# A change to a kernel

A Trainium2 kernel in raw Bass. Each change is traced through the code before it is run; then its result is given, and at the end why.

## The inputs

From the reference program:

~~~python
D_MODEL = 1024
BATCH = 1
SEQ = 256
DEPTH = 2
HEAD_DIM = 64
MOBA_HEADS = 8
SB_HEADS = 8
MOBA_WIDTH = MOBA_HEADS * HEAD_DIM
SB_WIDTH = SB_HEADS * HEAD_DIM
ATTN_IN = 3 * (MOBA_WIDTH + SB_WIDTH)
ATTN_OUT = MOBA_WIDTH + SB_WIDTH
MOBA_BLOCK = 256
MOBA_TOPK = 3
MOBA_Q_CHUNK = 32
SB_Q_BLOCK = 128
ROPE_THETA = 500000.0
ROPE_DIMS = HEAD_DIM // 4
GDN_HEADS = 8
GDN_HEAD_DIM = 128
GDN_WIDTH = GDN_HEADS * GDN_HEAD_DIM
GDN_IN = 4 * GDN_WIDTH + 2 * GDN_HEADS
GDN_CONV = 4
GDN_CHUNK = 64
FFN_HIDDEN = -(-8 * D_MODEL // (3 * 256)) * 256
N_EVEN = (DEPTH + 1) // 2
N_ODD = DEPTH // 2
EPS = 1e-6
CTX_LEN = 256
GRID_W = 64
D_FF = 2816
N_MOD = 9
D_MIX = 1024
F_GROUPS = 4
F_GROUP_DIM = 64
F_W = F_GROUPS * F_GROUP_DIM
CONV_HEADS = 4
CONV_HEAD_DIM = 64
CONV_W = CONV_HEADS * CONV_HEAD_DIM
CONV_K = 3
MLA_HEADS = 8
QK_NOPE = 64
QK_ROPE = 32
V_DIM = 64
Q_LORA = 384
KV_LORA = 256
MLA_OUT = MLA_HEADS * V_DIM
ROPE_BASE = 10000.0
AXIS_ROPE = QK_ROPE // 2
Q_BLOCK = 128
def setup_inputs(seed=0):
    out = dict(first_inputs(seed))
    for name, value in second_inputs(seed + 1).items():
        if name != "x":
            out[name + "_2"] = value
    return out
def setup_inputs(seed=0):
    import zlib
    import numpy as np
    out = dict(_drawn_inputs(seed))
    spreads = {}
    factors = {'norm_mix_g': 2.749,
     'gdn_norm_g': 4.95,
     'ctx_2': 3.817,
     'ffn1_norm_2': 8.0,
     'mix_norm_2': 5.676,
     'q_norm_2': 38.927,
     'kv_norm_2': 41.057,
     'ffn2_norm_2': 42.153,
     'final_norm_2': 8.129}
    for name, (base, spread) in spreads.items():
        noise = np.random.default_rng([zlib.crc32(name.encode()), seed]).standard_normal(out[name].shape)
        drawn = base * np.exp(spread * noise) if base else spread * noise
        out[name] = jnp.asarray(drawn.astype(out[name].dtype))
    for name, factor in factors.items():
        out[name] = (out[name] * factor).astype(out[name].dtype)
    return out
~~~

## The kernel

This version passes the check below. Parts that the changes do not touch are left out, as marked.

~~~python
from contextlib import ExitStack
import numpy as np
import concourse.bass as bass
from concourse import mybir
F32 = mybir.dt.float32
F32R = mybir.dt.float32r
I32 = mybir.dt.int32
ACT = mybir.ActivationFunctionType
ALU = mybir.AluOpType
AX_X = mybir.AxisListType.X
P = 128
D = 1024
KD = D // P
# ... lines 14 to 23 left out
MLA_SCALE = float(MLA_QK) ** -0.5
F_DIM = 64
ROPE_THETA = 500000.0
MOD1, MOD2 = 6, 9
RING = 4
AHEAD = 3
# ... lines 30 to 36 stand in the diff
def constants():
    p = np.arange(P)[:, None]
    f = np.arange(P)[None, :]
    c = {}
    c["ident"] = (p == f) * 1.0
    c["ones"] = np.ones((P, P))
# ... lines 43 to 90 left out
    at, cols = {}, []
    for name, a in c.items():
        at[name] = (sum(x.shape[1] for x in cols), a.shape[1])
# ... lines 94 to 96 left out
VECTOR_TILES = (
    (("ada_b", 96), ("c", 8), ("c_2", 8), ("c_ctx_2", 8)),
    (("b_mod_2", 72), ("norm_mix_g", 16), ("norm_ffn_g", 16), ("final_norm_g", 8), ("gdn_norm_g", 1)),
    (("b_mod_2'", 72), ("ffn1_norm_2", 16), ("mix_norm_2", 16), ("ffn2_norm_2", 16), ("final_norm_2", 8)),
# ... lines 101 to 103 left out
    at = {}
    for n, rows in enumerate(VECTOR_TILES):
# ... lines 106 to 127 left out
    st = [("setup",), ("modulation", "first", 0, FIRST_UNITS)]
# ... lines 129 to 156 left out
    for layer in range(2):
# ... lines 158 to 175 left out
def number(stages):
    g = h_blocks = a_blocks = units = norms = subs = silus = sqs = ssqs = 0
    slot_dmas = [0] * RING
    tiles = []
    conv = 0
    for i, s in enumerate(stages):
        if isinstance(s, Linear):
# ... lines 183 to 189 left out
            for j in range(s.n):
# ... lines 191 to 193 left out
                tiles.append((s, j))
# ... lines 195 to 209 left out
        elif s[0] == "modulation":
# ... lines 211 to 235 left out
    return tiles
def build(nc, dram, out, stages):
    tiles = number(stages)
    table, const_at = constants()
    vec_at = vector_columns()
    with ExitStack() as stack:
        def sb(name, shape, dt=F32):
            return stack.enter_context(nc.sbuf_tensor(name, shape, dt))
        def sem(name):
            return stack.enter_context(nc.semaphore(name))
        SLOT = KD * P
        raw = sb("raw", [P, RING, SLOT])
        w_hi = sb("w_hi", [P, RING, SLOT], F32R)
        w_lo = sb("w_lo", [P, RING, SLOT], F32R)
        x = sb("x", [P, KD, 2 * T])
        h_hi = sb("h_hi", [P, KD, 2 * T], F32R)
        h_lo = sb("h_lo", [P, KD, 2 * T], F32R)
        ada_raw = sb("ada_raw", [P, 2, 2, HALF])
        ada_acc = sb("ada_acc", [P, 2, HALF])
        mod1 = sb("mod1", [P, 2 * MOD1 * KD])
        mod2 = sb("mod2", [P, 2, 2 * MOD2 * KD])
# ... lines 257 to 262 stand in the diff
        rstd = sb("rstd", [P, 2 * T])
        tmp = sb("tmp", [P, 4, T])
        heads_c = sb("heads_c", [P, 2, HEADS])
        base = nc.sbuf_base
        limit = nc.sbuf_usable_end
        def at(name, kib, shape, dt=F32):
            offset = (base + 63) // 64 * 64 + int(kib * 1024)
            size = int(np.prod(shape[1:])) * 4
            assert offset + size <= limit, (name, offset + size - limit)
            return nc.alloc_sbuf_tensor_at(name, shape, dt, offset=offset)
        a_hi = at("a_hi", 0, [P, KD, 2 * T], F32R)
        a_lo = at("a_lo", 16, [P, KD, 2 * T], F32R)
        silu_g = at("silu_g", 32, [P, 2, 2 * T])
        a_f = at("a_f", 36, [P, 2, 2 * T])
        x_in = at("x_in", 0, [P, 2, D])
        ctx_in = at("ctx_in", 8, [P, 2, D])
# ... lines 279 to 285 stand in the diff
        v_tok = at("v_tok", 33, [P, NT, D])
        sc = at("sc", 41, [P, 2, 3 * P])
        scn = at("scn", 44, [P, 2, 3 * P])
        pr = at("pr", 47, [P, 2, 3 * P])
        pt = at("pt", 50, [P, 2, 3 * P])
# ... lines 291 to 324 left out
        p2 = at("p2", 28, [P, 2, 2, 2 * T])
        pt2 = at("pt2", 36, [P, 2, 4, T])
        stat2 = at("stat2", 44, [P, 16, 8])
        ps = stack.enter_context(nc.psum_tensor("ps", [P, 8, 2 * T], F32))
        def const(name, k=None):
# ... lines 330 to 336 stand in the diff
        s_vecT = sem("vectors_transposed")
        s_vec = sem("vector_columns_ready")
        s_zero = sem("vector_rows_cleared")
        s_cond = sem("conditions_ready")
        s_xT = sem("input_block_transposed")
        s_xcopy = sem("input_block_copied")
        s_ang = sem("angles_ready")
        s_rope = sem("rope_tables_ready")
        s_raw = [sem(f"raw_tile_loaded_{k}") for k in range(RING)]
        s_hi = sem("tile_hi_written")
        s_lo = sem("tile_lo_written")
        s_tile = sem("tile_multiplied")
        s_evac = sem("tile_result_taken")
        s_ada_in = [sem(f"modulation_rows_loaded_{k}") for k in range(2)]
        s_ada_use = sem("modulation_rows_used")
        s_ada_T = sem("modulation_sums_transposed")
        s_mod = sem("modulation_columns_written")
        s_silu = sem("silu_done")
        s_ahi = sem("hidden_hi_written")
        s_alo = sem("hidden_lo_written")
        s_sq = sem("residual_squared")
        s_ssq = sem("square_sums_ready")
        s_ssT = sem("square_sums_over_partitions")
        s_rstd = sem("rstd_ready")
        s_nt = sem("normed_block_ready")
        s_nhi = sem("normed_block_hi_written")
        s_h = sem("h_block_written")
        s_conv = sem("conv_tap_added")
        s_outT = sem("output_block_transposed")
        s_outc = sem("output_copied")
        s_out = sem("output_stored")
        act_chain, dve_chain = sem("scalar_step"), sem("vector_step")
        done = {}
        def event(name):
            if name not in done:
                done[name] = sem(name)
            return done[name]
        def w_rows(lin):
            name, layer = lin.weight
            r = dram[name][layer][lin.row0:lin.row0 + lin.kt * P, :]
# ... lines 377 to 393 left out
        def spread(a, n):
            return a.unsqueeze(1).to_broadcast([P, n, a.shape[-1]])
        def tiles_before(st):
            i = next(n for n, s in enumerate(stages) if s is st)
            return sum(s.n for s in stages[:i] if isinstance(s, Linear))
# ... lines 399 to 419 left out
        def attention_tensor(pe, st):
            mm, tr = nc.tensor.matmul, nc.tensor.transpose
            pe.wait_ge(s_evac, tiles_before(st))
            pe.wait_ge(s_mod, units_before(st))
# ... lines 424 to 482 left out
        def attention_scalar(act, st):
            for m in range(4):
                act.wait_ge(event("values_turned"), m + 1)
                dst = v_tok[:, :, 2 * m * P:(2 * m + 2) * P].rearrange("p t (i n) -> p i t n", i=2)
                nc.scalar.copy(dst, ps[:, 4 + m, :].rearrange("p (i t n) -> p i t n", i=2, t=NT)).then_inc(event("v_tok_written"), 1)
# ... lines 488 to 498 left out
            def out_weights(u):
                if u < 8:
                    act.wait_ge(event("middle"), u + 1)
                    nc.scalar.copy(pt[:, u % 2], ps[:, 2 + u % 2, 0:3 * P]).then_inc(event("weights_out"), 1)
# ... lines 503 to 505 left out
            for i in range(18):
# ... lines 507 to 510 left out
                if i >= 3 and i % 2:
                    b = (i - 3) // 2
                    act.wait_ge(event("pair_attended"), b + 1)
                    nc.scalar.copy(h_hi[:, b, 0:T], ps[:, 4 + b % 2, 0:T]).then_inc(event("att_hi"), 1)
# ... lines 515 to 574 left out
        def delta_tensor(pe, st):
            mm, tr = nc.tensor.matmul, nc.tensor.transpose
            pe.wait_ge(s_silu, delta_silus(st))
            pe.wait_ge(s_mod, units_before(st))
# ... lines 579 to 673 left out
        def delta_scalar(act, st):
            A = nc.scalar.activation
            act.wait_ge(s_silu, delta_silus(st))
            act.wait_ge(event("ab_copied"), 1)
            A(gates[:, 3], gates[:, 1], ACT.Sigmoid).then_inc(event("beta_ready"), 1)
# ... lines 679 to 681 left out
            A(gates[:, 2], gates[:, 2], ACT.Ln, bias=1.0).then_inc(event("gate_logs"), 1)
            for j in range(8):
                if j >= 2:
                    act.wait_ge(event("qk_sums"), j - 1)
                A(sq[:, j % 2], blk(2 * j, 2), ACT.Square).then_inc(event("qk_squared"), 1)
# ... lines 687 to 689 left out
            for j in range(8):
                act.wait_ge(event("qk_logs"), j + 1)
                A(qk_r[:, j], qk_r[:, j], ACT.Exp, scale=-0.5).then_inc(event("qk_rstd"), 1)
            act.wait_ge(event("g_cumulated"), 1)
            A(gates[:, 2], gates[:, 1], ACT.Exp)
            A(gates[:, 4], gates[:, 0], ACT.Exp).then_inc(event("gate_exps"), 1)
            for G in range(2):
                for s, gr in ((0, 2 * G), (1, 2 * G + 1)):
                    act.wait_ge(event("decay_logs"), gr + 1)
                    A(q_g[:, s], ps[:, 4 * s, :].rearrange("p (i c n) -> p i c n", i=2, c=2)[:, :, 1, :], ACT.Exp)
                    A(d_e[s], d_c[s], ACT.Exp).then_inc(event("decays"), 1)
                for level in range(7):
                    for s in range(2):
# ... lines 703 to 706 left out
                        nc.scalar.copy(inv_t[:, s], ps[:, s, :].rearrange("p (m n) -> p m n", m=4)).then_inc(event("merge_bx_copied"), 1)
                groups = ((0, 2 * G), (1, 2 * G + 1))
                for s, gr in groups:
                    act.wait_ge(event("delta_out"), gr + 1)
                    A(o_sq[:, s], ps[:, 4 * s, :], ACT.Square).then_inc(event("delta_squared"), 1)
# ... lines 712 to 715 left out
                for s, gr in groups:
                    A(rstd_of(s), rstd_of(s), ACT.Exp, scale=-0.5).then_inc(event("delta_rstd"), 1)
                for s, gr in groups:
                    act.wait_ge(event("delta_gated"), gr + 1)
                    nc.scalar.copy(h_hi[:, 2 * gr:2 * gr + 2, 0:T], o_sq[:, s].rearrange("p (b n) -> p b n", b=2)).then_inc(event("delta_hi"), 1)
# ... lines 721 to 725 left out
        def delta_vector(dve, st):
# ... lines 727 to 743 left out
            flat = lambda n: gates[:, n].rearrange("p c h -> p (c h)")
            link(dve, V.tensor_copy(flat(0), ps[:, 1, 0:16]), "dve")
            V.tensor_tensor(flat(1), ps[:, 1, 16:32], flat(0), ALU.subtract).then_inc(event("g_cumulated"), 1)
# ... lines 747 to 842 left out
        def mixer_tensor(pe, st):
            mm = nc.tensor.matmul
            layer, n_s = st[1], 2 - st[1]
            pe.wait_ge(s_evac, tiles_before(st))
            pe.wait_ge(s_mod, units_before(st))
# ... lines 848 to 875 left out
        def mixer_scalar(act, st):
            layer, n_s = st[1], 2 - st[1]
            b, nb = 4 * mixer_base(st), 2 * mixer_base(st)
            act.wait_ge(s_evac, tiles_before(st))
            def fourier_out(i):
                f, c = i % 2, i // 2
                act.wait_ge(event("fourier_done"), b + i + 1)
                nc.scalar.copy(h_hi[:, f, cols(c)], ps[:, 2 + i % 2, 0:T]).then_inc(event("mixed_hi"), 1)
            for i in range(2 * n_s):
# ... lines 885 to 887 left out
                nc.scalar.copy(fm[:, i % 2], ps[:, i % 2, :].rearrange("p (t n) -> p t n", t=NT)).then_inc(event("fourier_copied"), 1)
# ... lines 889 to 898 left out
            for i in range(2):
                lb = lat_base(st)
                for k, (blk_, dst, c) in enumerate(latent_parts(n_s)[i]):
                    n = lb + (0 if i == 0 else 4) + k
                    act.wait_ge(event("latent_scaled"), n + 1)
                    nc.scalar.copy(lat_hi[:, dst, cols(c)], tmp[:, n % 4]).then_inc(event("latent_hi"), 1)
            for f in range(2):
                act.wait_ge(event("conv_mixed"), nb + f + 1)
                nc.scalar.copy(h_hi[:, 2 + f, 0:n_s * T], cv[:, f, 0:n_s * T]).then_inc(event("conv_hi"), 1)
# ... lines 908 to 912 left out
        def mixer_vector(dve, st):
            V = nc.vector
            layer, n_s = st[1], 2 - st[1]
# ... lines 916 to 976 left out
        def mla_tensor(pe, st):
            mm, tr = nc.tensor.matmul, nc.tensor.transpose
# ... lines 979 to 1031 left out
        def mla_scalar(act, st):
            units, b0, L = mla_units(st), mla_base(st), mixer_base(st)
            for h in range(HEADS):
                act.wait_ge(event("v2_turned"), 8 * L + h + 1)
                v = ps[:, 4 + h % 2, :].rearrange("p (t n) -> p t n", t=4)[:, :, DH:P]
                nc.scalar.copy(v_tok2[:, :, h * DH:(h + 1) * DH], v).then_inc(event("v_tok2_written"), 1)
                nc.scalar.copy(kv[DH:MLA_QK, h, :], proj2[DH:MLA_QK, 13, :]).then_inc(event("keys_whole"), 1)
# ... lines 1039 to 1046 left out
            for i in range(n + 2):
                if i < n:
                    exps(i)
                if 1 <= i < n + 1:
                    nk = units[i - 1][3]
                    act.wait_ge(event("mla_turned"), b0 + i)
                    nc.scalar.copy(pt2[:, (i - 1) % 2, 0:nk // P, 0:P], ps[:, 4, 0:nk].rearrange("p (k n) -> p k n", n=P)).then_inc(event("mla_copied_act"), 1)
                if i >= 3 and i % 2:
                    b = (i - 3) // 2
                    act.wait_ge(event("mla_pair"), b0 // 2 + b + 1)
                    nc.scalar.copy(h_hi[:, 4 + b % 4, cols(b // 4)], ps[:, 6 + b % 2, 0:T]).then_inc(event("mla_hi"), 1)
# ... lines 1058 to 1098 left out
        def lat_blocks(lin):
            i = next(n for n, s in enumerate(stages) if s is lin)
            total = 0
            for s in stages[:i]:
                if not isinstance(s, Linear) and s[0] == "mixer":
                    total += 4 + 3 * (1 if s[1] else 2)
            return total
        block = stack.enter_context(nc.Block())
# ... lines 1107 to 1129 stand in the diff
                sp.dma_start(heads_c[:, 0, :], dram["gdn_a_log"].to_broadcast([P, HEADS])).then_inc(s_rest, 16)
                sp.dma_start(heads_c[:, 1, :], dram["gdn_dt_bias"].to_broadcast([P, HEADS])).then_inc(s_rest, 16)
            def load(lin, j, b):
                g = lin.g0 + (j if b is None else BODY * b + j)
                first = lin.g0 + j
                slot = first % RING
                if not (isinstance(g, int) and g < RING):
                    sp.wait_ge(s_lo, g - RING + 1)
                rows = w_rows(lin)
                dst = raw[:, slot, 0:lin.kt * P].rearrange("p (k n) -> p k n", k=lin.kt)
                for to, col, n in lin.pieces(j, b):
                    src = rows[:, :, bass.ds(col, n)]
                    sp.dma_start(dst[:, :, to:to + n], src).then_inc(s_raw[slot], 16)
            def unit_pair(ada, k, u):
                which, first, unit0 = ada
                name, per = ("ada_w", 2 * MOD1) if which == "first" else ("w_mod_2", 2 * MOD2)
# ... lines 1146 to 1169 stand in the diff
                ada = (st.ada[0], st.ada[1], st.unit0) if st.ada else None
                for j in range(BODY if st.loads is None else st.n):
                    if st.g0 + j >= FIRST_UNITS:
                        load(st, j, None)
                    if pending and j < BODY:
                        unit_pair(pending[0], j, pending[1])
                pending = None
                if st.loads is None:
                    with_unit = min(hosted + 1, st.bodies)
                    over_bodies(sp, st, with_unit, lambda b: [(load(st, k, b), unit_pair(ada, k, b + (st.unit0 - 1))) for k in range(BODY)], 1)
                    over_bodies(sp, st, st.bodies, lambda b: [load(st, k, b) for k in range(BODY)], max(with_unit, 1))
                if hosted and hosted == st.bodies:
                    pending = (ada, st.unit0 + hosted - 1)
            for k in range(BODY if pending else 0):
                unit_pair(pending[0], k, pending[1])
            if any(not isinstance(s, Linear) and s[0] == "norm" and s[1] == "final" for s in stages):
                sp.wait_ge(s_outc, 2)
            sp.dma_start(out[0].rearrange("(t p) d -> p t d", p=P), y_out[:]).then_inc(s_out, 16)
            sp.wait_ge(s_out, 16)
        @block.gpsimd
        def _(pool):
            for st in stages:
                if isinstance(st, Linear):
# ... lines 1193 to 1207 left out
        def _(pe):
            mm, tr = nc.tensor.matmul, nc.tensor.transpose
            def tile(lin, j, b, h_waits):
                g = lin.g0 + (j if b is None else BODY * b + j)
# ... lines 1212 to 1214 left out
                src = lin.more.get("source", "h")
                s0 = lin.more.get("source0", 0)
                hi, lo = {"h": (h_hi, h_lo), "a": (a_hi, a_lo), "lat": (lat_hi, lat_lo)}[src]
                pe.wait_ge(s_lo, g + 1)
                if not (isinstance(g, int) and g < RING):
# ... lines 1220 to 1227 left out
            def unit_sums(lin_ada, unit0, b):
                dual = lin_ada[0] == "second"
                pe.wait_ge(s_ada_use, KD * (unit0 + b + 1))
                if not (isinstance(b, int) and unit0 + b == 0):
                    pe.wait_ge(s_mod, unit0 + b)
                for c in range(2 if dual else 1):
# ... lines 1234 to 1239 stand in the diff
            def waits(lin):
                src = lin.more.get("source", "h")
                if src == "a":
                    return lambda k: (s_alo, lin.a0 - lin.kt + k + 1)
                if src == "lat":
                    total = lat_blocks(lin)
                    return lambda k: (event("lat_written"), total)
                i = next(n for n, s in enumerate(stages) if s is lin)
                prev = stages[i - 1]
                if not isinstance(prev, Linear) and prev[0] == "norm":
# ... lines 1250 to 1252 left out
            def linear(lin):
                w = waits(lin)
                hosted, before = lin.ada[2] if lin.ada else 0, carried(lin)
                def body(b, first=None):
                    for k in range(BODY):
                        if isinstance(b, int):
                            tile(lin, BODY * b + k, None, first if k == 0 else None)
                        else:
                            tile(lin, k, b, None)
                        if k == 0 and not isinstance(b, int):
                            if hosted:
                                unit_sums(lin.ada, lin.unit0 - 1, b)
                        elif k == 0 and 1 <= b <= hosted:
                            unit_sums(lin.ada, lin.unit0 - 1, b)
                        elif k == 0 and b == 0 and before:
                            unit_sums(before.ada, lin.unit0 - 1, 0)
                if lin.loads is None:
# ... lines 1270 to 1275 left out
                    if hosted == lin.bodies and not carries(lin):
                        unit_sums(lin.ada, lin.unit0, hosted - 1)
                else:
                    for j in range(lin.n):
                        tile(lin, j, None, w if j == 0 else None)
            for st in stages:
# ... lines 1282 to 1291 stand in the diff
                            pe.wait_ge(s_xcopy, k - 3)
                        for t in range(2):
# ... lines 1294 to 1305 stand in the diff
                        norm_sums(st[3], at_["ssq"])
                    if st[1] == "final":
                        for k in range(KD):
                            pe.wait_ge(s_nt, at_["subs"] + k + 1)
                            if k >= 4:
                                pe.wait_ge(s_outc, 1)
                            for t in range(2):
                                last = tr(ps[:, 2 * (k // 4) + t, (k % 4) * P:(k % 4 + 1) * P], x[:, k, t * P:(t + 1) * P], ident)
# ... lines 1314 to 1323 left out
        def tile_of(g):
            return tiles[g] if g < len(tiles) else None
        def steps_of(eng, lin, ahead, epilogue, split, after_body, last_of_body=None):
            def straight(j):
                nxt = tile_of(lin.g0 + j + ahead)
                if nxt:
                    split(nxt[0], nxt[1], None)
                k, b = j % BODY, j // BODY
# ... lines 1332 to 1336 left out
                if last_of_body is not None and k == BODY - 1:
                    last_of_body(lin, b)
            loops = lin.bodies - 1 if lin.loads is None and lin.bodies >= 3 else 0
            def body(b):
                for k in range(BODY):
                    split(lin, k + ahead, b)
# ... lines 1343 to 1347 left out
            if loops:
                for j in range(BODY):
                    straight(j)
                over_bodies(eng, lin, loops, body, 1)
            for j in range(loops * BODY, lin.n):
                straight(j)
        def split_index(lin, j, b):
            g = lin.g0 + (j if b is None else BODY * b + j)
            return g, (lin.g0 + j) % RING
        def raw_count(lin, j, b):
            if b is None:
                return 16 * lin.dmas[j]
            return 16 * (lin.dmas[j % BODY] + j // BODY) + 16 * b
        @block.scalar
        def _(act):
            A = nc.scalar.activation
            def split(lin, j, b):
                g, slot = split_index(lin, j, b)
                n = lin.kt * P
                act.wait_ge(s_raw[slot], raw_count(lin, j, b))
                if not (isinstance(g, int) and g < RING):
                    act.wait_ge(s_tile, g - RING + 1)
                nc.scalar.copy(w_hi[:, slot, 0:n], raw[:, slot, 0:n]).then_inc(s_hi, 1)
            def epilogue(lin, j, b):
                g, slot = split_index(lin, j, b)
                n = lin.tokens
                act.wait_ge(s_hi, g + AHEAD + 2 if b is not None else min(g + AHEAD + 2, len(tiles)))
                if lin.kind == "swiglu":
                    if j % 2 == 0:
                        act.wait_ge(s_tile, g + 1)
                        A(silu_g[:, (j // 2) % 2, 0:n], ps[:, slot, 0:n], ACT.Silu).then_inc(s_silu, 1)
                    else:
                        act.wait_ge(s_evac, g + 1)
                        blk_ = j // 2 if b is None else 2 * b + j // 2
                        dst = a_hi[:, blk_, 0:n] if isinstance(blk_, int) else \
                            a_hi[:].rearrange("p k n -> p (k n)")[:, bass.ds(b * (4 * T) + (j // 2) * 2 * T, n)]
                        nc.scalar.copy(dst, a_f[:, (j // 2) % 2, 0:n]).then_inc(s_ahi, 1)
                elif lin.kind == "project":
                    act.wait_ge(s_tile, g + 1)
                    dst = proj[:, j * T:(j + 1) * T] if b is None else proj[:, bass.ds(b * (BODY * T) + j * T, T)]
                    nc.scalar.copy(dst, ps[:, slot, 0:n]).then_inc(s_evac, 1)
                elif lin.kind in ("delta_in", "delta_gate"):
                    act.wait_ge(s_evac, g + 1)
                    t0 = (0 if lin.kind == "delta_in" else 24) + j
                    dst = proj[:, t0 * T:(t0 + 1) * T] if b is None else proj[:, bass.ds(b * (BODY * T) + t0 * T, T)]
                    f = ACT.Silu if t0 < 32 else ACT.Copy
                    A(dst, y_conv[:, j % 2], f).then_inc(s_silu, 1)
                elif lin.kind == "residual" and lin.more["last"]:
                    act.wait_ge(s_evac, g + 1)
                    A(sq[:, j % 2, 0:n], x[:, j, 0:n], ACT.Square).then_inc(s_sq, 1)
            for st in stages:
# ... lines 1399 to 1408 stand in the diff
                        act.wait_ge(s_xcopy, k + 1)
# ... lines 1410 to 1415 stand in the diff
                    mode, which, tokens, a0 = st[1:]
                    act.wait_ge(s_ssT, a0["n"] + 1)
                    link(act, A(rstd[:, 0:tokens], ps[:, NORM_BANK, 0:tokens], ACT.Ln, scale=1.0 / D, bias=const("eps")), "act")
                    A(rstd[:, 0:tokens], rstd[:, 0:tokens], ACT.Exp, scale=-0.5).then_inc(s_rstd, 1)
                    if mode == "mod":
                        i = a0["subs"]
                        for k in range(KD):
                            for c in streams(tokens):
                                act.wait_ge(s_nt, i + 1)
                                A(h_hi[:, k, cols(c)], tmp[:, i % 4], ACT.Identity, bias=coef[:, c, 1, k:k + 1]).then_inc(s_nhi, 1)
                                i += 1
                        if a0["n"] == 0:
                            act.wait_ge(s_ang, 1)
                            A(rope[:, 1, :], ang[:, 0, :], ACT.Sin).then_inc(s_rope, 1)
                            A(rope[:, 0, :], ang[:, 1, :], ACT.Sin, scale=-1.0, bias=const("half_pi")).then_inc(s_rope, 1)
                    if mode == "replace":
                        for k in range(KD):
# ... lines 1433 to 1435 left out
                            A(sq[:, k % 2, 0:T], x[:, k, 0:T], ACT.Square).then_inc(s_sq, 1)
# ... lines 1437 to 1445 left out
        def _(dve):
            V = nc.vector
            def split(lin, j, b):
                g, slot = split_index(lin, j, b)
                n = lin.kt * P
                dve.wait_ge(s_hi, g + 1)
                V.tensor_tensor(w_lo[:, slot, 0:n], raw[:, slot, 0:n], w_hi[:, slot, 0:n].bitcast(F32), ALU.subtract).then_inc(s_lo, 1)
            def mod_columns(which, c, u, n, b=None):
                t = mod1[:] if which == "first" else mod2[:, c]
                return t[:, 4 * u:4 * u + n] if b is None else t[:, bass.ds(b * 4 + 4 * u, n)]
# ... lines 1456 to 1468 stand in the diff
                    row = 2 * k + i
                    for c in range(2 if dual else 1):
                        col = (c + 1 if dual else 0) * KD + row
                        if row:
                            if c == 0:
                                dve.wait_ge(s_ada_use, total * KD + row)
                            last = V.scalar_tensor_tensor(out=ada_acc[:, c], in0=rows[:, i], scalar=cond[:, col:col + 1],
                                                          in1=ada_acc[:, c], op0=ALU.mult, op1=ALU.add)
                        else:
                            last = V.tensor_scalar(ada_acc[:, c], rows[:, i], cond[:, col:col + 1], None, ALU.mult)
                    last.then_inc(s_ada_use, 1)
            def ada_sum(which, first, u_run, b):
                dual = which == "second"
                dve.wait_ge(s_ada_T, u_run + b + 1)
                for c in range(2 if dual else 1):
                    dst = mod_columns(which, c, first, 4, b)
                    last = V.tensor_reduce(dst, ps[:, ADA_A + c, :].rearrange("p (q n) -> p q n", q=4), AX_X, ALU.add)
                last.then_inc(s_mod, 1)
            def after_body(lin, k, b):
                hosted = lin.ada[2] if lin.ada else 0
                known = isinstance(b, int)
                if k == 0:
                    if known and b == 0:
                        before = carried(lin)
                        if before:
                            ada_sum(before.ada[0], before.ada[1] + before.ada[2] - 1, lin.unit0 - 1, 0)
                    elif hosted and (not known or b <= hosted):
                        ada_sum(lin.ada[0], lin.ada[1] - 1, lin.unit0 - 1, b)
                if hosted and (not known or b < hosted):
                    ada_rows(lin.ada[0], k, lin.unit0, b)
            def last_of_body(lin, b):
                if lin.ada and b == lin.bodies - 1 and b < lin.ada[2] and not carries(lin):
                    ada_sum(lin.ada[0], lin.ada[1], lin.unit0, b)
            def angles():
                dve.wait_ge(s_rest, 64)
                link(dve, V.tensor_copy(ang[:, 2, :], pos_i[:]), "dve")
                link(dve, V.tensor_scalar(ang[:, 0, :], ang[:, 2, :], const("freq"), None, ALU.mult), "dve")
                magic = 12582912.0
                link(dve, V.tensor_scalar(ang[:, 1, :], ang[:, 0, :], 1.0 / (2 * np.pi), magic, ALU.mult, ALU.add), "dve")
                link(dve, V.tensor_scalar(ang[:, 1, :], ang[:, 1, :], magic, None, ALU.subtract), "dve")
                c1 = 6.28125
                c2 = float(np.float32(np.round((2 * np.pi - c1) * 2 ** 19) / 2 ** 19))
                c3 = float(np.float32(2 * np.pi - c1 - c2))
                for cc_ in (c1, c2, c3):
                    link(dve, V.scalar_tensor_tensor(out=ang[:, 0, :], in0=ang[:, 1, :], scalar=-cc_, in1=ang[:, 0, :], op0=ALU.mult, op1=ALU.add), "dve")
                link(dve, V.tensor_scalar(ang[:, 0, :], ang[:, 0, :], 3.1415925, -3.1415925, ALU.min, ALU.max), "dve")
                link(dve, V.tensor_scalar(ang[:, 2, :], ang[:, 0, :], -1.0, None, ALU.mult), "dve")
                V.tensor_tensor(ang[:, 1, :], ang[:, 0, :], ang[:, 2, :], ALU.max).then_inc(s_ang, 1)
            def hidden_lo(lin, q, b):
                n, pair = lin.tokens, q if b is None else 2 * b + q
                dve.wait_ge(s_ahi, lin.a0 + pair + 1)
# ... lines 1520 to 1525 left out
            def epilogue(lin, j, b):
# ... lines 1527 to 1530 left out
                dve.wait_ge(s_lo, g + AHEAD + 1 if b is not None else min(g + AHEAD + 1, len(tiles)))
# ... lines 1532 to 1545 left out
                if kind in ("delta_in", "delta_gate"):
# ... lines 1547 to 1553 left out
                    c0 = vec_at["gdn_conv_w"]
                    step = lin.conv0 + 3 * (j if b is None else BODY * b + j)
                    for d in range(4):
                        col = c0 + 24 * (3 - d) + j
                        w = vec[:, col:col + 1] if b is None else vec[:, bass.ds(b * BODY + col, 1)]
# ... lines 1559 to 1564 left out
                elif kind == "residual":
                    which, layer = lin.more["gate"]
# ... lines 1567 to 1589 left out
            def gates_of(lin):
                which, layer = lin.more["gate"]
                stack_, _, i, factor = NORMS[which]
                dve.wait_ge(s_mod, lin.unit0 - (1 if carried(lin) else 0))
                for c in streams(lin.tokens):
                    m, bias = modulation(stack_, layer, i + 2, c)
# ... lines 1596 to 1601 left out
            def modulation(stack_, layer, i, c):
                if stack_ == "first":
                    return mod1[:, (MOD1 * layer + i) * KD:(MOD1 * layer + i + 1) * KD], \
                        vec[:, vec_at["ada_b"] + (MOD1 * layer + i) * KD:][:, 0:KD]
                a = vec_at["b_mod_2'" if layer else "b_mod_2"] + i * KD
                return mod2[:, c, (MOD2 * layer + i) * KD:(MOD2 * layer + i + 1) * KD], vec[:, a:a + KD]
            for st in stages:
                if isinstance(st, Linear):
                    if st.kind == "residual":
                        if st.more["first"]:
                            gates_of(st)
                        if st.more["last"]:
                            def epi(lin, j, b):
                                epilogue(lin, j, b)
                                if j:
                                    squares(lin, j - 1)
                            steps_of(dve, st, AHEAD, epi, split, after_body, last_of_body)
                            squares(st, KD - 1)
# ... lines 1620 to 1638 stand in the diff
                        name, layer = which
                        stack_, gain, i, _ = NORMS[name]
                        dve.wait_ge(s_mod, units_before(st))
                        for c in streams(tokens):
                            m, bias = modulation(stack_, layer, i + 1, c)
                            V.tensor_tensor(coef[:, c, 3], m, bias, ALU.add)
                            m, bias = modulation(stack_, layer, i, c)
                            link(dve, V.tensor_tensor(coef[:, c, 1], m, bias, ALU.add), "dve")
                            g = vec_at[gain] + KD * layer
                            link(dve, V.scalar_tensor_tensor(out=coef[:, c, 0], in0=coef[:, c, 3], scalar=1.0, in1=vec[:, g:g + KD],
                                                             op0=ALU.add, op1=ALU.mult), "dve")
                    dve.wait_ge(s_rstd, a0["n"] + 1)
                    if mode == "mod":
                        parts = [(k, c) for k in range(KD) for c in streams(tokens)]
                        i0 = a0["subs"]
# ... lines 1654 to 1658 left out
                        for m, (k, c) in enumerate(parts):
                            if m >= 4:
                                dve.wait_ge(s_h, a0["h"] + m - 3)
                            V.scalar_tensor_tensor(out=tmp[:, (i0 + m) % 4], in0=x[:, k, cols(c)], scalar=coef[:, c, 0, k:k + 1],
                                                   in1=rstd[:, cols(c)], op0=ALU.mult, op1=ALU.mult).then_inc(s_nt, 1)
                            if m >= 2:
# ... lines 1665 to 1670 stand in the diff
                            dve.wait_ge(s_sq, a0["sq"] + k + 1)
                            if k == 0:
                                last = V.tensor_copy(ssq[:, 0:T], sq[:, 0, 0:T])
                            else:
                                last = V.tensor_tensor(ssq[:, 0:T], ssq[:, 0:T], sq[:, k % 2, 0:T], ALU.add)
                            if k == KD - 1:
# ... lines 1677 to 1680 left out
                        for k in range(KD):
                            V.scalar_tensor_tensor(out=x[:, k, 0:T], in0=x[:, k, 0:T], scalar=vec[:, g + k:g + k + 1], in1=rstd[:, 0:T],
# ... lines 1683 to 1686 left out
                    else:
                        g = vec_at["final_norm_2"]
                        for k in range(KD):
                            V.scalar_tensor_tensor(out=x[:, k, 0:T], in0=x[:, k, 0:T], scalar=vec[:, g + k:g + k + 1], in1=rstd[:, 0:T],
# ... lines 1691 to 1704 left out
_INS = ["x", "c", "positions", "ada_w", "ada_b", "norm_mix_g", "norm_ffn_g", "attn_w_in", "attn_w_out", "gdn_w_in",
        "gdn_conv_w", "gdn_a_log", "gdn_dt_bias", "gdn_norm_g", "gdn_w_out", "ffn_w_in", "ffn_w_out",
        "final_norm_g", "c_2", "ctx_2", "c_ctx_2", "w_mod_2", "b_mod_2", "ffn1_norm_2", "ffn1_w_in_2", "ffn1_w_out_2",
        "mix_norm_2", "w_in_2", "conv_w_2", "q_norm_2", "w_uq_2", "kv_norm_2", "w_ukv_2", "w_out_2", "ffn2_norm_2",
        "ffn2_w_in_2", "ffn2_w_out_2", "final_norm_2"]
def kernel(**inputs):
# ... lines 1711 to 1713 left out
    arrays["constants"] = constants()[0]
    nc = bacc.Bacc("TRN2", target_bir_lowering=False, num_devices=1)
    dram = {name: nc.dram_tensor(f"in_{name}", list(a.shape), mybir.dt.from_np(a.dtype), kind="ExternalInput").ap()
            for name, a in arrays.items()}
    out = nc.dram_tensor("out", [1, T, D], F32, kind="ExternalOutput").ap()
    build(nc, dram, out, plan())
    r = run_bass_kernel_spmd(nc, [{f"in_{name}": a for name, a in arrays.items()}], core_ids=[0])
    return r.results[0]["out"]
~~~

## The check

Each version is built for the chip and then run in the instruction-level simulator with its race detector on. The run must end, and the outputs must be finite and agree with the reference within bounds. A version can fail by a data race, a semaphore race, a deadlock, NaN or inf, wrong values, a read of memory that it has not written, or a refusal by the build. The simulator fills memory that was never written with NaN and refuses most reads of bytes that still belong to an earlier tile.

## Change 1, to the kernel above

~~~diff
--- before.py
+++ after.py
@@ -30,7 +30,7 @@
 BODY = 4
 X_BANKS = (1, 2, 3, 6)
 FIRST_UNITS = 4
-FIRST = 8
+FIRST = 4
 HALF = 512
 ADA_A, NORM_BANK = 4, 7
 FFN_PARTS = ((0, 8), (8, 8), (16, 6))
@@ -257,6 +257,7 @@
         consts = sb("consts", [P, table.shape[1]])
         vec = sb("vec", [P, 4 * P])
         cond = sb("cond", [P, 3 * KD])
+        cond_wide = sb("cond_wide", [P, KD, 32])
         coef = sb("coef", [P, 2, 4, KD])
         ssq = sb("ssq", [P, 2 * T])
         sq = sb("sq", [P, 2, 2 * T])
@@ -279,7 +280,7 @@
         vec_in = at("vec_in", 16, [P, 4, P])
         pos_i = at("pos_i", 18, [P, T], I32)
         ang = at("ang", 19, [P, 3, T])
-        ada_first = at("ada_first", 22, [P, FIRST, 2, HALF])
+        ada_first = at("ada_first", 22, [P, FIRST, FIRST_UNITS * HALF])
         y_out = at("y_out", 0, [P, 2, D])
         proj = at("proj", 0, [P, 33 * T])
         rope = at("rope", 60, [P, 2, T])
@@ -330,7 +331,8 @@
             a, n = const_at[name]
             return consts[:, a:a + n] if k is None else consts[:, a + k * T:a + (k + 1) * T]
         ident, ones = const("ident"), const("ones")
-        s_in = sem("vectors_and_unit_matrices_loaded")
+        s_in0 = sem("conditions_and_unit_matrices_loaded")
+        s_in = sem("vectors_loaded")
         s_xin = sem("streams_loaded")
         s_rest = sem("tables_loaded")
         s_first = [sem(f"first_modulation_rows_loaded_{k}") for k in range(FIRST)]
@@ -1107,23 +1109,12 @@
         @block.sync
         def _(sp):
             head = const_at["upto"][0]
-            sp.dma_start(consts[:, 0:head], dram["constants"][:, 0:head]).then_inc(s_in, 16)
-            sp.wait_ge(s_zero, 1)
-            for t, rows in enumerate(VECTOR_TILES):
-                r = 0
-                for name, k in rows:
-                    if name.startswith("b_mod_2"):
-                        layer = 1 if name.endswith("'") else 0
-                        src = dram["b_mod_2"][layer:layer + 1]
-                    else:
-                        src = dram[name]
-                    rank = len(src.shape)
-                    letters = "abc"[:rank]
-                    flat = src.rearrange(" ".join(letters) + " -> (" + " ".join(letters) + ")") if rank > 1 else src
-                    sp.dma_start(vec_in[r:r + k, t, :], flat.rearrange("(r q) -> r q", q=P)).then_inc(s_in, 16)
-                    r += k
-            sp.dma_start(x_in[:], dram["x"][0].rearrange("(t p) d -> p t d", p=P)).then_inc(s_xin, 16)
-            sp.dma_start(ctx_in[:], dram["ctx_2"][0].rearrange("(t p) d -> p t d", p=P)).then_inc(s_xin, 16)
+            sp.dma_start(consts[:, 0:head], dram["constants"][:, 0:head]).then_inc(s_in0, 16)
+            def first_rows(k):
+                if k >= FIRST:
+                    sp.wait_ge(event("first_rows_multiplied"), k - FIRST + 1)
+                src = dram["ada_w"][0][k * P:(k + 1) * P, 0:FIRST_UNITS * HALF]
+                sp.dma_start(ada_first[:, k % FIRST], src).then_inc(s_first[k % FIRST], 16)
             def load_tables():
                 sp.dma_start(consts[:, head:], dram["constants"][:, head:]).then_inc(s_rest, 16)
                 sp.dma_start(pos_i[:], dram["positions"].to_broadcast([P, T])).then_inc(s_rest, 16)
@@ -1146,24 +1137,21 @@
                 layer, column = first // per, first % per - unit0
                 w = dram[name][layer].rearrange("(k p) n -> p k n", p=P)
                 src = w[:, 2 * k:2 * k + 2, bass.ds((u + column) * HALF, HALF)]
-                if isinstance(u, int) and u < FIRST_UNITS:
-                    i = KD // 2 * u + k
-                    if i >= FIRST:
-                        sp.wait_ge(s_ada_use, 2 * (i - FIRST + 1))
-                    sp.dma_start(ada_first[:, i % FIRST], src).then_inc(s_first[i % FIRST], 16)
-                    return
                 sp.wait_ge(s_ada_use, KD * u + 2 * (k - 1))
                 sp.dma_start(ada_raw[:, k % 2], src).then_inc(s_ada_in[k % 2], 16)
             pending = None
             for st in stages:
                 if not isinstance(st, Linear) and st[0] == "modulation":
-                    for u in range(st[3]):
-                        for k in range(KD // 2):
-                            unit_pair((st[1], st[2], 0), k, u)
-                        if u == 2:
+                    for k in range(2):
+                        first_rows(k)
+                    sp.dma_start(x_in[:], dram["x"][0].rearrange("(t p) d -> p t d", p=P)).then_inc(s_xin, 16)
+                    sp.dma_start(ctx_in[:], dram["ctx_2"][0].rearrange("(t p) d -> p t d", p=P)).then_inc(s_xin, 16)
+                    for k in range(2, KD):
+                        first_rows(k)
+                    for g in range(min(BODY, len(tiles))):
+                        load(*tiles[g], None)
+                        if g == 1:
                             load_tables()
-                        if u < len(tiles) and u < BODY:
-                            load(*tiles[u], None)
                 if not isinstance(st, Linear):
                     continue
                 hosted = st.ada[2] if st.ada else 0
@@ -1234,6 +1222,12 @@
                     for q in range(4):
                         last = tr(ps[:, ADA_A + c, q * P:(q + 1) * P], ada_acc[:, c, q * P:(q + 1) * P], ident)
                 last.then_inc(s_ada_T, 1)
+            def first_products(k):
+                pe.wait_ge(s_first[k % FIRST], 16 * (k // FIRST + 1))
+                for j in range(FIRST_UNITS):
+                    last = mm(ps[32 * j:32 * j + 32, ADA_A, :], cond_wide[:, k, :], ada_first[:, k % FIRST, j * HALF:(j + 1) * HALF],
+                              start=(k == 0), stop=(k == KD - 1))
+                last.then_inc(event("first_rows_multiplied"), 1)
             def norm_sums(tokens, ready):
                 pe.wait_ge(s_ssq, ready)
                 mm(ps[:, NORM_BANK, 0:tokens], ones, ssq[:, 0:tokens], start=True, stop=True).then_inc(s_ssT, 1)
@@ -1282,10 +1276,15 @@
                 if isinstance(st, Linear):
                     linear(st)
                 elif st[0] == "setup":
-                    pe.wait_ge(s_in, 16 * (1 + sum(len(r) for r in VECTOR_TILES)))
-                    for t in range(4):
-                        last = tr(ps[:, 0, t * P:(t + 1) * P], vec_in[:, t, :], ident)
+                    pe.wait_ge(s_in0, 16 * (1 + len(VECTOR_TILES[0])))
+                    tr(ps[:, 0, 0:P], vec_in[:, 0, :], ident).then_inc(s_vecT, 1)
+                    pe.wait_ge(s_in, 16 * sum(len(r) for r in VECTOR_TILES[1:]))
+                    for t in range(1, 4):
+                        last = tr(ps[:, 5, t * P:(t + 1) * P], vec_in[:, t, :], ident)
                     last.then_inc(s_vecT, 1)
+                    pe.wait_ge(s_cond, 2)
+                    for k in range(2):
+                        first_products(k)
                     pe.wait_ge(s_xin, 32)
                     for k in range(KD):
                         if k >= 4:
@@ -1294,12 +1293,15 @@
                             tr(ps[:, X_BANKS[k % 4], t * P:(t + 1) * P], x_in[:, t, k * P:(k + 1) * P], ident)
                             last = tr(ps[:, X_BANKS[k % 4], T + t * P:T + (t + 1) * P], ctx_in[:, t, k * P:(k + 1) * P], ident)
                         last.then_inc(s_xT, 1)
-                    pe.wait_ge(s_vec, 1)
                 elif st[0] == "modulation":
-                    for b in range(st[3] - 1):
-                        unit_sums((st[1],), 0, b)
+                    for k in range(2, KD):
+                        first_products(k)
                     norm_sums(T, 1)
-                    unit_sums((st[1],), 0, st[3] - 1)
+                    pe.wait_ge(s_vec, 2)
+                    pe.wait_ge(event("first_sums_copied"), 1)
+                    for q in range(4):
+                        last = tr(ps[:, 5, q * P:(q + 1) * P], ada_acc[:, 0, q * P:(q + 1) * P], ident)
+                    last.then_inc(s_ada_T, FIRST_UNITS)
                 elif st[0] == "norm":
                     at_ = st[4]
                     if at_["n"]:
@@ -1399,10 +1401,24 @@
                 if isinstance(st, Linear):
                     steps_of(act, st, AHEAD + 1, epilogue, split, lambda *a: None)
                 elif st[0] == "setup":
+                    act.wait_ge(s_zero, 1)
+                    for t, rows in enumerate(VECTOR_TILES):
+                        r = 0
+                        for name, k in rows:
+                            if name.startswith("b_mod_2"):
+                                layer = 1 if name.endswith("'") else 0
+                                src = dram["b_mod_2"][layer:layer + 1]
+                            else:
+                                src = dram[name]
+                            rank = len(src.shape)
+                            letters = "abc"[:rank]
+                            flat = src.rearrange(" ".join(letters) + " -> (" + " ".join(letters) + ")") if rank > 1 else src
+                            act.dma_start(vec_in[r:r + k, t, :], flat.rearrange("(r q) -> r q", q=P)).then_inc(s_in if t else s_in0, 16)
+                            r += k
                     act.wait_ge(s_vec, 1)
-                    act.wait_ge(s_in, 16 * (1 + sum(len(r) for r in VECTOR_TILES)))
                     c0 = vec_at["c"]
                     A(cond[:], vec[:, c0:c0 + 3 * KD], ACT.Silu).then_inc(s_cond, 1)
+                    A(cond_wide[:, :, 0], vec[:, c0:c0 + KD], ACT.Silu).then_inc(s_cond, 1)
                     for k in range(KD):
                         act.wait_ge(s_xT, k + 1)
                         nc.scalar.copy(x[:, k, :], ps[:, X_BANKS[k % 4], :]).then_inc(s_xcopy, 1)
@@ -1410,6 +1426,9 @@
                         if k >= 2:
                             act.wait_ge(event("input_squares_added"), k - 1)
                         A(sq[:, k % 2, :], x[:, k, :], ACT.Square).then_inc(s_sq, 1)
+                elif st[0] == "modulation":
+                    act.wait_ge(event("first_rows_multiplied"), KD)
+                    nc.scalar.copy(ada_acc[:, 0], ps[:, ADA_A, :]).then_inc(event("first_sums_copied"), 1)
                     for g in range(min(AHEAD + 1, len(tiles))):
                         split(*tile_of(g), None)
                 elif st[0] == "norm":
@@ -1456,13 +1475,8 @@
             def ada_rows(which, k, u_run, b):
                 dual = which == "second"
                 total = u_run + b
-                if isinstance(total, int) and total < FIRST_UNITS:
-                    n = KD // 2 * total + k
-                    rows = ada_first[:, n % FIRST]
-                    dve.wait_ge(s_first[n % FIRST], 16 * (n // FIRST + 1))
-                else:
-                    rows = ada_raw[:, k % 2]
-                    dve.wait_ge(s_ada_in[k % 2], (total - FIRST_UNITS) * 32 + (k // 2 + 1) * 16)
+                rows = ada_raw[:, k % 2]
+                dve.wait_ge(s_ada_in[k % 2], (total - FIRST_UNITS) * 32 + (k // 2 + 1) * 16)
                 if k == 0 and not (isinstance(total, int) and total == 0):
                     dve.wait_ge(s_mod, total)
                 for i in range(2):
@@ -1620,19 +1634,19 @@
                             continue
                     steps_of(dve, st, AHEAD, epilogue, split, after_body, last_of_body)
                 elif st[0] == "setup":
+                    V.memset(cond_wide[:], 0.0)
                     V.memset(vec_in[:], 0.0).then_inc(s_zero, 1)
                     dve.wait_ge(s_vecT, 1)
-                    V.tensor_copy(vec[:], ps[:, 0, :]).then_inc(s_vec, 1)
-                    dve.wait_ge(s_cond, 1)
+                    V.tensor_copy(vec[:, 0:P], ps[:, 0, 0:P]).then_inc(s_vec, 1)
+                    dve.wait_ge(s_vecT, 2)
+                    V.tensor_copy(vec[:, P:4 * P], ps[:, 5, P:4 * P]).then_inc(s_vec, 1)
+                    dve.wait_ge(s_cond, 2)
                 elif st[0] == "modulation":
-                    for b in range(st[3]):
-                        for k in range(4):
-                            if b == FIRST_UNITS - 1 and k == 0:
-                                angles()
-                            ada_rows(st[1], k, 0, b)
-                        if 1 <= b <= min(AHEAD, len(tiles)):
-                            split(*tile_of(b - 1), None)
-                        ada_sum(st[1], st[2], 0, b)
+                    dve.wait_ge(s_ada_T, FIRST_UNITS)
+                    V.tensor_copy(mod1[:, 0:4 * FIRST_UNITS].rearrange("p (j q) -> p j q", q=4),
+                                  ps[:, 5, :].rearrange("p (q j r) -> p j q r", q=4, r=32)[:, :, :, 0]).then_inc(s_mod, FIRST_UNITS)
+                    for g in range(min(AHEAD, len(tiles))):
+                        split(*tile_of(g), None)
                 elif st[0] == "norm":
                     mode, which, tokens, a0 = st[1:]
                     if mode == "mod":
@@ -1665,6 +1679,8 @@
                                 lo(m - 2)
                         lo(len(parts) - 2)
                         lo(len(parts) - 1)
+                        if a0["n"] == 0:
+                            angles()
                     elif mode == "replace":
                         g = vec_at["final_norm_g"]
                         def add(k):
~~~

### Trace

1. Hunks in order.
   - `FIRST` goes from 8 to 4.
   - `cond_wide` [P, 8, 32] is new, 1 KiB per partition.
   - `ada_first` becomes [P, 4, 2048], still 32 KiB from offset 22 KiB.
   - `s_in` is split into `s_in0` and `s_in`.
   - SP: the vector DMAs leave; `first_rows` loads one 128-row block of `ada_w`, 2048 columns, per ring slot. `unit_pair` loses its branch for `u < FIRST_UNITS`. The modulation stage issues rows 0 and 1, x and ctx, rows 2 to 7, then tiles 0 to 3 with the tables after tile 1.
   - PE: `first_products` into bank 4; vector transposes into banks 0 and 5; in modulation, the rest of the products and four transposes into bank 5.
   - ACT: the vector DMAs, `cond_wide` column 0, a copy of bank 4 to `ada_acc[:, 0]`, then the first splits.
   - DVE: `ada_rows` loses its early branch. Modulation becomes one copy into `mod1` plus splits. `angles()` moves to the end of norm 0.

2. Do the loads of `vec_in` still count? `s_in0` gets 16 from the constants and 16 from each of the four rows of tile 0, and PE waits for `16 * (1 + len(VECTOR_TILES[0]))` = 80, the full sum. `s_in` is waited for at the full sum of the remaining tiles. ACT issues them after `act.wait_ge(s_zero, 1)`, so the memset of `vec_in` precedes them. ACT blocks on nothing that needs it before that. Ordered.

3. Is `cond_wide` written before PE reads it? DVE executes `V.memset(cond_wide[:], 0.0)` and then the `vec_in` memset that raises `s_zero`. The engine queue is strict FIFO, and ACT writes column 0 only after `s_vec` 1, which comes from a later DVE copy. PE waits `s_cond` 2, raised by both activations. Every byte is written: 31 columns of zeros, one of Silu of c. `vec[:, c0:c0 + KD]` is at column 96, inside the first copied 128 columns.

4. Banks. PE transposes tile 0 into bank 0 and DVE reads bank 0 while PE writes bank 5, so the two touch different banks. X uses 1, 2, 3, 6; the products use 4; the norm uses 7. The modulation transposes rewrite bank 5 after `pe.wait_ge(s_vec, 2)`, which is the DVE read of bank 5. ACT reads bank 4 after `first_rows_multiplied` 8. No conflict is found.

5. Accumulation. Output `ps[32 * j:32 * j + 32, ADA_A, :]` is quadrant j, 512 fp32 columns, one bank. `start=(k == 0)` clears bits over bank times quadrant only, as the Trainium skill's PSUM page measures, so the four open groups are independent. The output start partitions 0, 32, 64, 96 are column-tile positions, and lhsT [128, 32] with rhs [128, 512] fits.

6. The ring of `first_rows`. For k = 0..3 nothing is waited for. k = 4 waits `first_rows_multiplied` 1, so product 0 has finished with slot 0; k = 7 waits 4. PE at k = 4 waits `s_first[0]` 32. PE reaches products 0 and 1 before x; x is issued after rows 0 and 1 with no wait. Product 2 follows the input transposes, which depend only on x and ACT. This part runs to the end.

7. Layout of the result. After the transposes, `ps[p, 5, 128q + 32j + r]` is `ada_acc[32j + r, 128q + p]`. The copy picks r = 0 and writes `mod1[:, 4j + q]`, which is where `mod_columns` puts quarter q of unit j. The row index is 128k + p on both operands. Values agree with the former sums.

8. `angles()` now follows the last `lo`. ACT waits `s_ang` only after all its `s_nhi` increments, so DVE can finish `lo` and go on; `s_rest` 64 is four table DMAs, issued by SP after tiles 0 and 1, which need no wait as g < RING. ACT reads `ang` before it later writes `proj` over those bytes. Not a cycle.

9. The removed block's semaphores. Formerly `ada_rows` for units 0 to 3 did `last.then_inc(s_ada_use, 1)` for two rows in each of four k, 8 per unit, 32 in all. `ada_sum` raised `s_mod` four times, and `unit_sums` raised `s_ada_T` four times. The replacements carry `.then_inc(s_ada_T, FIRST_UNITS)` and `.then_inc(s_mod, FIRST_UNITS)`. What carries the 32 of `s_ada_use`? No added line names that semaphore. The products raise `first_rows_multiplied` instead. After modulation `s_ada_use` is 0.

10. Do later waits still count from unit 0? Numbering of units in `number` is left out, but the diff does not touch it, and the retained line `dve.wait_ge(s_ada_in[k % 2], (total - FIRST_UNITS) * 32 + (k // 2 + 1) * 16)` fits only a first hosted unit with total = 4. `s_mod` and `s_ada_T` are also advanced by 4 for that reason. So the first hosted unit has u = 4. SP, `unit_pair` with k = 0, u = 4: `sp.wait_ge(s_ada_use, KD * u + 2 * (k - 1))` = 32 - 2 = 30, while the value is 0.

11. Can anything raise it from 0 to 30? The only printed increment is in `ada_rows`. For the first hosted unit, DVE at k = 0 waits `s_ada_in[0]` for 0 + 16, which only the DMA behind SP's wait raises. SP waits for 30 from DVE, DVE waits for SP's rows. Even with the rows there, row 1 would wait `total * KD + row` = 33 with the value at 1, and PE's `unit_sums` would wait `KD * (4 + 1)` = 40. The left-out lines ran in the passing version, where the waits were met exactly at 8 per unit (the old `2 * (i - FIRST + 1)` fits two per pair), so they hold no spare 32.

12. Is a hosted unit certain? `mod1` has 96 columns, 24 units of four; four are made up front and the rest, with all of `mod2`, come through `unit_pair`. SP also issues the weight loads in the same program, so tiles after the first ring stop arriving and PE, ACT and DVE all stall.

13. Remaining places. `cond_wide` adds 1 KiB ahead of `base`; the total of the regions cannot be formed from the printed lines. An increment of 4 on a compute semaphore departs from the Trainium skill's overview, which says that compute semaphores go up by 1. Its engine pages do not say that the build refuses a larger step, so this stays a minor risk.

14. Weighing: setup, the first products and norm 0 are ordered and give the right columns. The missing 32 on `s_ada_use` is met on every schedule, in the first linear that hosts a modulation unit. The forecast is a hang, with SP waiting for 30 and DVE waiting for rows that SP never requests. A refusal by the build over space or the increment of 4 is the only rival, and is less likely.

Verdict before the run: it deadlocks (chance of passing: 4 in 100).

### Result

The version deadlocked.

~~~text
DeadlockException: Deadlock detected!
simulate(): machine quiescent with 15 timeline(s) still parked — deadlock:
  Core 0: DVE waits for SP, SP waits for DVE.
  The program has branches, so an instruction said to be still to come may never run.
  Core 0: DVE is stuck at I-19065 (EventSemaphore, just before kernel.py:1492): modulation_rows_loade
~~~

## Trying a fix

Step 11 found this: DVE, parked before line 1492 on `modulation_rows_loade` (cut there), waits for rows that SP withholds, needing 30 on `s_ada_use`. The missing 32 belong on ACT's copy into `ada_acc`, which completes those sums; later counts then stand, `first_sums_copied` becoming redundant.

~~~diff
--- before.py
+++ after.py
@@ -1299,5 +1299,5 @@
                     norm_sums(T, 1)
                     pe.wait_ge(s_vec, 2)
-                    pe.wait_ge(event("first_sums_copied"), 1)
+                    pe.wait_ge(s_ada_use, KD * FIRST_UNITS)
                     for q in range(4):
                         last = tr(ps[:, 5, q * P:(q + 1) * P], ada_acc[:, 0, q * P:(q + 1) * P], ident)
@@ -1429,5 +1429,5 @@
                 elif st[0] == "modulation":
                     act.wait_ge(event("first_rows_multiplied"), KD)
-                    nc.scalar.copy(ada_acc[:, 0], ps[:, ADA_A, :]).then_inc(event("first_sums_copied"), 1)
+                    nc.scalar.copy(ada_acc[:, 0], ps[:, ADA_A, :]).then_inc(s_ada_use, KD * FIRST_UNITS)
                     for g in range(min(AHEAD + 1, len(tiles))):
                         split(*tile_of(g), None)
~~~

The copy brings `s_ada_use` to 32, so SP passes 30 and 32, DVE reaches 33 after its first row, and PE finds 40 after eight rows. DVE's increments follow `s_mod` 4, hence PE's wait for 32, so no early increment can release it. The new risk is one increment of 32 on a compute instruction; the step of 4 already ran. A fault in the stages behind the deadlock could still show, which is the larger doubt. Chance of passing: 84 in 100.

The patched version passed the check.

The run confirms that 32 from ACT's copy satisfies the unchanged waits, and that an increment of 32 builds and simulates; the patched version was not run on a chip. The patch cures the fault. It gives up no part of the change: PE still waits for the same copy, now through `s_ada_use`. The 30 in the try assumes u = 4, inferred in step 10 from numbering that is left out.

## Why change 1 failed

A wait needs increments that reach its value; the code sets that rule, and the Trainium skill's page on debugging hangs lists unsatisfiable waits as a cause. Before the change the loop over `ada_rows(st[1], k, 0, b)` protected these lines: each call ran `last.then_inc(s_ada_use, 1)` twice, so units made up front and hosted units shared one running count. A chip would hang too (not run).

The trace in hindsight. Steps 9 to 11 decided it, and their counts hold.

Step 12 is false in "tiles after the first ring stop arriving". The printed lambda issues `load(st, k, b)` before `unit_pair`, so where the first linear takes that path tile 4 is still requested; the stop comes after it.

Step 6 is false in "depend only on x and ACT". ACT's printed loop waits for `input_squares_added` from k = 2 on, so PE's transposes for k = 7, which wait for `s_xcopy` 4, also need the first of those adds. The lines that make the adds are left out. The deadlock came later than this, so the step's conclusion stands.

Step 10 rested on left-out numbering for the first hosted unit being 4; the message prints no unit number, but the patched version's `KD * FIRST_UNITS`, which passed, fits it. The doubts in step 13 are settled for the build and simulator: a program came out and ran, and the patched version keeps both increments of 4 and adds one of 32. Neither shows anything about the chip.

To carry over. When a change replaces a loop that also advanced running semaphores, list every semaphore the removed calls incremented, and check that each total still reaches the absolute values in the later, unchanged waits.
